# A change to a kernel

A Trainium2 kernel in Tile. Each change is traced through the code before it is run; then its result is given, and at the end why.

## The inputs

From the reference program:

~~~python
D_MODEL = 1024
BATCH = 1
SEQ = 256
DEPTH = 2
CTX_LEN = 256
GRID_W = 64
MLA_HEADS = 8
QK_NOPE_DIM = 64
QK_ROPE_DIM = 32
QK_HEAD_DIM = QK_NOPE_DIM + QK_ROPE_DIM
V_HEAD_DIM = 64
Q_LORA_RANK = 256
KV_LORA_RANK = 128
MLA_OUT = MLA_HEADS * V_HEAD_DIM
CONV_DIM = 512
CONV_K = 3
IN_SPLITS = [Q_LORA_RANK,
             Q_LORA_RANK + KV_LORA_RANK,
             Q_LORA_RANK + KV_LORA_RANK + QK_ROPE_DIM,
             Q_LORA_RANK + KV_LORA_RANK + QK_ROPE_DIM + CONV_DIM,
             Q_LORA_RANK + KV_LORA_RANK + QK_ROPE_DIM + 2 * CONV_DIM]
D_IN = Q_LORA_RANK + KV_LORA_RANK + QK_ROPE_DIM + 3 * CONV_DIM
KV_COL_START = Q_LORA_RANK
KV_COL_END = Q_LORA_RANK + KV_LORA_RANK + QK_ROPE_DIM
MIX_WIDTH = MLA_OUT + CONV_DIM
D_FF = 2816
N_MOD = 9
ROPE_BASE = 10000.0
EPS = 1e-6
Q_BLOCK = 128
ATTN_SCALE = 1.0 / math.sqrt(QK_HEAD_DIM)
DEPTH_2 = 1
D_MIX = D_MODEL
ML_HEADS = 4
ML_HEAD_DIM = 128
ML_WIDTH = ML_HEADS * ML_HEAD_DIM
HG_HEADS = 4
CONV_W = 3
def setup_inputs(seed=0):
    out = dict(first_inputs(seed))
    for name, value in second_inputs(seed + 1).items():
        if name != "x":
            out[name + "_2"] = value
    return out
def setup_inputs(seed=0):
    import zlib
    import numpy as np
    out = dict(_drawn_inputs(seed))
    spreads = {}
    factors = {'ctx': 3.245,
     'b_ada': 3.037,
     'q_norm_w': 8.0,
     'kv_norm_w': 8.0,
     'norm1_w_2': 2.976,
     'mlstm_norm_w_2': 14.704,
     'hgrn_lb_logits_2': 8.0,
     'hgrn_norm_w_2': 3.113,
     'norm2_w_2': 6.541}
    for name, (base, spread) in spreads.items():
        noise = np.random.default_rng([zlib.crc32(name.encode()), seed]).standard_normal(out[name].shape)
        drawn = base * np.exp(spread * noise) if base else spread * noise
        out[name] = __import__('jax').numpy.asarray(drawn.astype(out[name].dtype))
    for name, factor in factors.items():
        out[name] = (out[name] * factor).astype(out[name].dtype)
    return out
~~~

## The kernel

This version passes the check below. Parts that the changes do not touch are left out, as marked.

~~~python
import math
from collections import deque
from contextlib import ExitStack
import numpy as np
import concourse.bass as bass
import concourse.tile as tile
from concourse import mybir
F32 = mybir.dt.float32
F32R = mybir.dt.float32r
I32 = mybir.dt.int32
U8 = mybir.dt.uint8
AF = mybir.ActivationFunctionType
# ... lines 13 to 15 left out
P = 128
T = 256
D = 1024
KD = 8
FF = 2816
NF = 22
# ... lines 22 to 25 left out
CHUNKS = [(0, 6), (6, 12), (12, 18), (18, 22)]
CTX = slice(0, T)
LAT = slice(T, 2 * T)
ALL = slice(0, 2 * T)
BOTH = [(CTX, 0), (LAT, 1)]
# ... lines 31 to 36 stand in the diff
    def __init__(self):
        self.cols, self.at, self.n = [], {}, 0
    def add(self, name, a):
        a = np.ascontiguousarray(a, np.float32)
        assert a.shape[0] == P
        self.at[name] = (self.n, a.shape[1])
        self.cols.append(a)
        self.n += a.shape[1]
    def array(self):
        return np.concatenate(self.cols, axis=1)
def _ktiles(w):
    K, M = w.shape
# ... lines 49 to 57 stand in the diff
    ar = (t // 64).astype(np.float32)[None, :] * inv[:, None]
    ac = (t % 64).astype(np.float32)[None, :] * inv[:, None]
    cos = np.concatenate([np.cos(ar), np.cos(ar), np.cos(ac), np.cos(ac)], axis=0)
    sin = np.concatenate([-np.sin(ar), np.sin(ar), -np.sin(ac), np.sin(ac)], axis=0)
    return cos.astype(np.float32), sin.astype(np.float32)
_SWAP = np.concatenate([np.arange(8, 16), np.arange(0, 8), np.arange(24, 32), np.arange(16, 24)])
def _layout(a):
    a = {k: np.asarray(v) for k, v in a.items()}
    out = {}
    out["xT"] = np.ascontiguousarray(
        np.concatenate([a["ctx"][0], a["x"][0]], axis=0).T.reshape(KD, P, 2 * T))
    out["c2T"] = np.ascontiguousarray(a["ctx_2"][0].T.reshape(KD, P, T))
    pk = _Pack()
    out["cc"] = np.concatenate([np.stack([_fm(a["c_ctx"]), _fm(a["c"][0])], axis=2).reshape(P, 16),
                                np.stack([_fm(a["c_ctx_2"]), _fm(a["c_2"][0])], axis=2).reshape(P, 16)], axis=1)
    pk.add("ident", np.eye(P, dtype=np.float32))
    pk.add("norm_w", _fm(a["norm_w"]))
    pk.add("b_ada", _fm(a["b_ada"]))
# ... lines 76 to 81 left out
    rope = np.zeros((P, T), np.float32)
# ... lines 83 to 85 left out
    pk.add("b_mod", _fm(a["b_mod_2"]))
    pk.add("norm1_w", _fm(a["norm1_w_2"]))
    pk.add("norm2_w", _fm(a["norm2_w_2"]))
    pk.add("final2_w", _fm(a["final_norm_w_2"]))
    gb = a["mlstm_gate_b_2"][0].reshape(4, 4)
    pk.add("gate_b", np.concatenate([np.tile(gb[i], 8) for i in (0, 2, 1, 3)])[:, None])
    pk.add("mconv", _fm(a["mlstm_conv_w_2"]))
    pk.add("mnorm", _fm(a["mlstm_norm_w_2"]))
    pk.add("hnorm", _fm(a["hgrn_norm_w_2"]))
    pk.add("fconv", _fm(a["ffn_conv_w_2"]))
    s, t = np.arange(P)[:, None], np.arange(P)[None, :]
    pk.add("tri", np.concatenate([np.where(s > t, BIG, 0.0), np.where(s < t, BIG, 0.0)], axis=1))
    out["pk"] = pk.array()
# ... lines 99 to 105 stand in the diff
            out[f"wfo{n}{i}"] = _ktiles(a[f"w_ffn{n}_out"][i])
        w = a["w_in"][i]
        kpe = w[:, 384:416]
        w = np.concatenate([w[:, 256:384], kpe, kpe, kpe, kpe[:, _SWAP], w[:, :256], w[:, 416:]], axis=1)
        out[f"win{i}"] = _ktiles(w)
        u = a["w_uq"][i].reshape(256, 8, 96)
        u = np.concatenate([u, u[:, :, 64:][:, :, _SWAP]], axis=2).reshape(256, 1024)
        out[f"wuq{i}"] = np.ascontiguousarray(u.reshape(2, P, 2, 4, P).transpose(2, 1, 3, 0, 4))
        kv = a["w_ukv"][i].reshape(128, 8, 128)
        out[f"wukv{i}"] = np.ascontiguousarray(
            np.concatenate([kv[:, :, :64].reshape(128, 512), kv[:, :, 64:].reshape(128, 512)], axis=1))
# ... lines 117 to 123 stand in the diff
    h = w[:, 2064:]
    out["w2"] = _ktiles(np.concatenate(
        [g, h[:, :512], h[:, 512:1536], w[:, 512:1024], w[:, :512], w[:, 1536:2048], h[:, 2048:]], axis=1))
    out["w2v"] = np.stack([_moving(h[:, 1536:2048]), _moving(w[:, 1024:1536])])
    out["wo2"] = _ktiles(a["w_out_2"][0])
    w = a["w_up_2"][0]
    out["wup"] = np.stack([_ktiles(w[:, :FF]), _ktiles(w[:, FF:])], axis=1)
    out["wdn"] = _ktiles(a["w_down_2"][0])
    return out, pk.at
class Trunk:
    def __init__(self, ctx, tc, aps, at):
        self.tc, self.nc, self.a, self.at = tc, tc.nc, aps, at
        pool = lambda name, bufs, **k: ctx.enter_context(tc.tile_pool(name=name, bufs=bufs, **k))
        self.cp = pool("cp", 1)
        self.xp = pool("xp", 8)
        self.ap = pool("ap", 21)
        self.wr = pool("wr", 5)
        self.ws = pool("ws", 4)
        self.tmp = pool("tmp", 8)
# ... lines 143 to 149 stand in the diff
        self.ones = self.cp.tile([P, T], F32, name="ones")
# ... lines 151 to 157 stand in the diff
        nc.sync.dma_start(out=self.pk[:, :n], in_=self.a["pk"][:, :n])
        self.ident = self.col("ident", 0, P)
        return lambda: nc.sync.dma_start(out=self.pk[:, n:], in_=self.a["pk"][:, n:])
    def col(self, name, i=0, n=1):
        o, _ = self.at[name]
        return self.pk[:, o + i:o + i + n]
    def ps(self, tag="B"):
        return self.pp.tile([P, 512], F32, tag=tag, name="ps", bufs={"A": 4, "B": 2, "O": 1}[tag])
    def next_ps(self):
        self.turn += 1
        return "OAB"[self.turn % 3]
    def slot(self, shape, dt=F32, name="a", tag="a"):
        return self.ap.tile([P] + list(shape), dt, tag=tag, name=name, **({"bufs": 4} if tag == "e" else {}))
    def pair(self, tag="a"):
        return self.slot([2, 512], F32R, "pr", tag)
    def tb(self, n=512, name="tb"):
        return self.tmp.tile([P, n], F32, tag="t", name=name)
    def ub(self, name="ub"):
        return self.tmp.tile([P, 512], F32, tag="u", name=name, bufs=2)
    def sm(self, n, name="sm"):
        return self.small.tile([P, n], F32, tag="s", name=name)
    def acc(self):
        return self.accp.tile([P, 512], F32, tag="acc", name="acc")
    def raw(self, src, shape, tag="wr"):
        t = (self.wr if tag == "wr" else self.ap).tile([P] + list(shape), F32, tag=tag, name="wr")
        self.nc.sync.dma_start(out=t, in_=src)
        return t
    def weight(self, src, a, b, pool=False):
        return self.split_w(self.raw(src, [a, b]), a, b, pool)
    def split_w(self, raw, a, b, pool=False, tag="ws"):
        nc = self.nc
        w = (self.ws if tag == "ws" else self.ap).tile([P, 2, a, b], F32R, tag=tag, name="ws")
        nc.scalar.copy(w[:, 0], raw)
        (nc.gpsimd if pool else nc.vector).tensor_tensor(out=w[:, 1], in0=raw, in1=w[:, 0], op=ALU.subtract)
# ... lines 192 to 197 left out
        mm(ps, sh, mh, start=start, stop=False)
        mm(ps, sh, ml, start=False, stop=False)
        mm(ps, sl, mh, start=False, stop=stop)
    def proj(self, h, w, sl, tag="B", hsl=None):
        ps = self.ps(tag)
# ... lines 203 to 207 left out
    def proj_n(self, h, ws, sls, tags):
        pss = [self.ps(t) for t in tags]
        n = len(h)
        for sl in sls:
            for k0, k1 in ((0, n - 5), (n - 5, n)):
                order = [(k, i) for k in range(k0, k1) for i in range(len(ws))]
                for k, i in order if k0 == 0 else sorted(order, key=lambda o: o[1]):
# ... lines 215 to 217 left out
        return pss
    def silu_c(self, name):
        nc = self.nc
        c32 = self.cp.tile([P, 2 * KD + 30], F32, name="c32_" + name)
        nc.vector.memset(c32, 0.0)
# ... lines 223 to 233 stand in the diff
            ps = box["ps"]
            for k, wt in zip((k0, k0 + 1), wts):
                for j in range(4):
                    nc.tensor.matmul(ps[32 * j:32 * j + 32], c32[:, 2 * k:2 * k + 32], wt[:, j, :],
                                     start=k == 0, stop=k == KD - 1)
            if k0 < KD - 2:
                return
# ... lines 241 to 249 stand in the diff
        while self.done < n and self.queue:
            self.done += 1
            load, piece = self.queue.popleft()
            piece(self.loaded.popleft() if self.loaded else load("wr"))
# ... lines 254 to 290 stand in the diff
            nc.scalar.activation(acc[:, sl], src[:, sl], AF.Square, scale=w)
        else:
            sq = self.tb(512, "sq")
            nc.scalar.activation(sq[:, sl], src[:, sl], AF.Square, scale=w)
            (nc.gpsimd if pool else nc.vector).tensor_tensor(out=acc[:, sl], in0=acc[:, sl], in1=sq[:, sl],
                                                             op=ALU.add)
    def rsqrt_small(self, ms, n):
# ... lines 298 to 303 left out
        for _ in range(3):
# ... lines 305 to 308 left out
    def rsmall(self, acc, n, sl):
        nc = self.nc
        c0, c1 = sl.start // P, sl.stop // P
        nt = c1 - c0
        ps = self.ps("A")
        for c in range(c0, c1):
            nc.tensor.matmul(ps[:, c - c0:c - c0 + 1], acc[:, c * P:c * P + P], self.ones[:, 0:1],
# ... lines 316 to 319 left out
    def spread(self, r, nt, sl):
        nc = self.nc
        dg = self.tb(512, "dg")
        nc.vector.tensor_tensor(out=dg[:, :nt * P].rearrange("p (c t) -> p c t", t=P),
                                in0=self.ident.unsqueeze(1).to_broadcast([P, nt, P]),
                                in1=r.unsqueeze(2).to_broadcast([P, nt, P]), op=ALU.mult)
        pr = self.ps("A")
        nc.tensor.matmul(pr[:, sl], self.ones[:, 0:P], dg[:, :nt * P], start=True, stop=True)
        return pr
    def rstat(self, acc, n, sl):
        return self.spread(self.rsmall(acc, n, sl), (sl.stop - sl.start) // P, sl)
    def modulate(self, h, x, r, A, sh, k, sl, s):
# ... lines 332 to 335 left out
        nc.scalar.activation(h[k][:, 0, sl], t[:, sl], AF.Identity, bias=sh[:, k, s:s + 1])
        nc.vector.scalar_tensor_tensor(out=h[k][:, 1, sl], in0=t[:, sl], scalar=sh[:, k, s:s + 1],
                                       in1=h[k][:, 0, sl], op0=ALU.add, op1=ALU.subtract)
    def norms(self, x, A, sh, streams, each=None, bg=0, pre=None):
        acc = self.acc()
        if len(streams) > 1:
            self.ahead(bg)
        h, todo = [], []
        for i, (sl, s) in enumerate(streams):
            for m in range(KD):
                if each:
                    each(m, sl, s)
                self.sumsq(acc, x[m], sl, m == 0, pool=len(streams) > 1)
                if pre and i == len(streams) - 1 and m == 3:
                    self.pre = [self.weight(src, KD, P) for src in pre]
                    self.ahead(bg)
                if todo:
                    h.append(self.pair())
                    todo.pop(0)()
            r = self.rstat(acc, D, sl)
            todo = [lambda k=k, r=r, sl=sl, s=s: self.modulate(h, x, r, A, sh, k, sl, s) for k in range(KD)]
            if i == len(streams) - 1:
                self.bg(bg)
        for f in todo:
            if len(h) < KD:
                h.append(self.pair())
            f()
        return h
    def residual(self, ps, x, gate, m, streams):
        for sl, s in streams:
            self.nc.vector.scalar_tensor_tensor(out=x[m][:, sl], in0=ps[:, sl], scalar=gate[:, m, s:s + 1],
                                                in1=x[m][:, sl], op0=ALU.mult, op1=ALU.add)
    def down_group(self, src, k0, nk, m0, nm, pool=False):
        return self.split_w(self.raw_group(src, k0, nk, m0, nm), nm * nk, P, pool)
    def raw_group(self, src, k0, nk, m0, nm):
        raw = self.wr.tile([P, nm * nk, P], F32, tag="wr", name="wr")
        self.nc.sync.dma_start(out=raw.rearrange("p (m k) c -> p m k c", k=nk),
                               in_=src[m0:m0 + nm, :, k0:k0 + nk, :].rearrange("m p k c -> p m k c"))
        return raw
    def down(self, x, acts, w, j, m, sl, gate, streams, tag=None, hsl=None):
        ps = self.proj(acts, w[:, :, j:j + len(acts), :], sl, tag or self.next_ps(), hsl)
        self.residual(ps, x, gate, m, streams)
    def tail(self, x, acts, src, k0, gate, hsl=None, pool=False):
        nk = len(acts)
        nm = KD // nk
        ws = []
        for g in range(nk):
            if 2 * g < nk:
                w = self.down_group(src, k0, nk, nm * g, nm, pool)
                ws += [w[:, :, nk * i:nk * i + nk] for i in range(nm)]
            else:
                raw = self.raw_group(src, k0, nk, nm * g, nm)
                for i in range(0, nm, 4 // nk):
                    w = self.split_w(raw[:, nk * i:nk * i + 4], 4, P, pool, "a")
# ... lines 390 to 396 stand in the diff
                n = ups(f)
                up(f, acts[f - c0:f - c0 + n])
# ... lines 399 to 415 stand in the diff
            n = len(out)
            ws = self.pre if f == 0 else [self.weight(wi[f, u], KD, P) for u in range(2)]
            if f == 0 and self.begun:
                pss, self.begun = self.begun, None
                for ps, w in zip(pss, ws):
                    for k in range(4, KD):
                        self.mm3(ps, w[:, 0, k, :], w[:, 1, k, :], h[k][:, 0], h[k][:, 1], False, k == KD - 1)
            else:
                pss = self.proj_n(h, ws, [s[0] for s in streams] if f == 0 else [sl],
                                  ["A", "A", "B", "B"] if n == 2 else ["AAB"[f % 3]] * 2)
            for i, a in enumerate(out):
                sg = self.tb(512, "sg")
                nc.scalar.activation(sg[:, sl], pss[2 * i][:, sl], AF.Silu)
                nc.vector.tensor_tensor(out=sg[:, sl], in0=sg[:, sl], in1=pss[2 * i + 1][:, sl], op=ALU.mult)
                self.split(sg[:, sl], a, sl)
        return self.ffn(x, sl, lambda f: 2 if f == 0 else 1, up, wo, gate, streams, bg)
    def small_norm(self, src, n, nw, sl):
        nc = self.nc
        acc = self.acc()
        for i, s in enumerate(src):
            self.sumsq(acc, s, sl, i == 0)
        r = self.rstat(acc, n, sl)
        out = []
        for i, s in enumerate(src):
# ... lines 440 to 444 left out
            out.append(pr)
        return out
    def rope(self, ps, out):
        nc = self.nc
        rp = self.col("rope", 0, T)
        t = self.tb(512, "rp")
# ... lines 451 to 457 stand in the diff
        streams = BOTH if full else ONLY_LAT
        W = lambda j: self.weight(win[j], KD, P)
        conv = []
        cw = self.col("conv_w", 12 * li, 12)
        s0 = 0 if full else 1
        v3 = lambda t: t.rearrange("p (s t) -> p s t", t=T)[:, s0:]
        def conv_tile(j):
            gc = self.proj(h, W(8 + j), osl)
            u = self.ub("cu")
# ... lines 467 to 469 left out
            y = self.ub("cy")
# ... lines 471 to 473 left out
            for tap, o, i in ((0, slice(1, T), slice(0, T - 1)), (2, slice(0, T - 1), slice(1, T))):
                nc.vector.scalar_tensor_tensor(out=v3(y)[:, :, o], in0=v3(u)[:, :, i],
                                               scalar=cw[:, 4 * tap + j:4 * tap + j + 1], in1=v3(y)[:, :, o],
                                               op0=ALU.mult, op1=ALU.add)
            yield
            gb = self.proj(h, W(4 + j), osl)
            nc.vector.tensor_tensor(out=y[:, osl], in0=y[:, osl], in1=gb[:, osl], op=ALU.mult)
# ... lines 481 to 487 stand in the diff
                yield from conv_tile(j)
            for g in range(4):
                w = self.down_group(wo, 4, 4, 2 * g, 2)
# ... lines 491 to 497 stand in the diff
                next(fill, None)
        lat = self.slot([2, 512], name="lat", tag="e")
        lat2 = self.slot([2, 512], name="lat2", tag="e")
        ws = self.pre
        if full:
# ... lines 503 to 510 left out
        for i, cq in enumerate(cqs):
            nc.scalar.copy(lat2[:, i, osl], cq[:, osl])
        step()
        kvn, = self.small_norm([lat[:, 0]], 128, self.col("kv_norm_w", li, 1), ALL)
        cqn = self.small_norm([lat2[:, 0], lat2[:, 1]], 256, self.col("q_norm_w", 2 * li, 2), osl)
        step()
        wkv = self.weight(self.a[f"wukv{li}"].rearrange("p (k m) -> p k m", m=512), 2, 512)
        kt, qt, vt = [], [], []
        for j in range(4):
            ps = self.ps("A")
            jj = slice(P * j, P * j + P)
            self.mm3(ps, wkv[:, 0, 0, jj], wkv[:, 1, 0, jj], kvn[:, 0], kvn[:, 1], True, True)
            k2 = self.slot([2, 512], name="kt")
            for o in range(2):
                nc.scalar.copy(k2[0:64, o], ps[64 * o:64 * o + 64])
                nc.gpsimd.tensor_copy(k2[64:96, o], krot[64:96])
                kt.append(k2[:, o])
        step()
        for j in range(4):
            ps = self.ps("A")
            jj = slice(P * j, P * j + P)
# ... lines 532 to 535 left out
            vt.append(v2[:, j % 2])
        for hd in range(HEADS):
            if hd % 4 == 0:
                wq = self.weight(self.a[f"wuq{li}"][hd // 4].rearrange("p h k m -> p (h k) m"), KD, P)
# ... lines 540 to 546 left out
            qt.append(q)
        att, pos = [], {}
        units = [(pr, tq) for pr in range(4) for tq in range(0 if full else 2, 4)]
        def weights(pr, tq):
            n = (2 if tq < 2 else 4) * P
            pes = []
            for hd in (2 * pr, 2 * pr + 1):
                S = self.ps("A")
# ... lines 555 to 560 left out
                nc.scalar.activation(pe[:, :n], S[:, :n], AF.Exp, bias=st[:, 1:2], scale=ATTN_SCALE,
# ... lines 562 to 565 left out
                pes.append(pe)
            return pes
        def apply(pr, tq, pes):
# ... lines 569 to 574 left out
            for o, pe in enumerate(pes):
                pt = self.ps("A")
# ... lines 577 to 583 left out
                pts.append(s)
# ... lines 585 to 594 left out
            att.append(a)
        pes = weights(*units[0])
        for i, u in enumerate(units):
            step(1 if full else 2)
# ... lines 599 to 602 left out
        for g in range(2):
            w = self.down_group(wo, 0, 2, 4 * g, 4)
            for i in range(4):
                self.down(x, att[:2], w, 2 * i, 4 * g + i, osl, gate, streams)
        return self.tail(x, att[2:], wo, 2, gate)
    def start(self):
# ... lines 609 to 611 left out
        for m in range(KD):
            t = self.xp.tile([P, 512], F32, tag="x", name="x")
            nc.sync.dma_start(out=t, in_=self.a["xT"][m])
            x.append(t)
# ... lines 616 to 619 left out
    def first_vector(self, half, v, tag):
        nc = self.nc
        mod, A = self.mod[0], self.A[0]
        fs = slice(4 * half, 4 * half + 4)
        ps = self.pp.tile([P, 256], F32, tag="G", name="pg", bufs=1) if tag == "G" else self.ps(tag)
        for q in range(4):
            wt = self.raw(self.a["wstart"][half, v, q].rearrange("p k j n -> p (k j) n"), [8, P], "a")
            for k in range(2):
                for j in range(4):
                    nc.tensor.matmul(ps[32 * j:32 * j + 32, :P], self.c32[:, 4 * q + 2 * k:4 * q + 2 * k + 32],
                                     wt[:, 4 * k + j], start=q + k == 0, stop=q + k == 4)
        tr = self.tmp.tile([P, 256], F32, tag="g", name="gtr", bufs=1)
        nc.vector.transpose(out=tr[:, :P], in_=ps[:, :P])
        tr = tr[:, :P].rearrange("p (f i) -> p f i", i=32)
        nc.vector.tensor_tensor(
            out=mod[:, v, fs], in0=tr[:, :, 0:2],
            in1=self.col("b_ada", 8 * v + 4 * half, 4).unsqueeze(2).to_broadcast([P, 4, 2]), op=ALU.add)
        if v:
            self.gain(A[:, 0, fs], mod[:, 1, fs], self.col("norm_w", 4 * half, 4))
    def first_norm(self, x):
        acc = self.acc()
        self.first_vector(0, 1, "G")
        self.first_vector(0, 0, "O")
        for m in range(KD):
            self.sumsq(acc, x[m], ALL, m == 0)
        r = self.rstat(acc, D, ALL)
        wi = self.a["wfi10"]
        self.pre = [self.weight(wi[f, u], KD, P) for f in range(2) for u in range(2)]
        h = [self.pair() for _ in range(KD)]
        def half(k0):
            for k in range(k0, k0 + 4):
                for sl, s in BOTH:
                    self.modulate(h, x, r, self.A[0][:, 0], self.mod[0][:, 0], k, sl, s)
        half(0)
        self.begun = [self.ps(t) for t in "AABB"]
        for k in range(4):
            for i, (ps, w) in enumerate(zip(self.begun, self.pre)):
                if (k, i) == (2, 0):
                    self.first_vector(1, 1, "G")
# ... lines 659 to 661 left out
        half(4)
        return h
    def layers(self):
        nc = self.nc
        x, h = self.start()
# ... lines 667 to 683 stand in the diff
            self.sumsq(acc, x[k], CTX, k == 0)
        rc = self.sm(2, "rc")
        nc.vector.tensor_copy(rc, self.rsmall(acc, D, CTX))
        return x, each, rc
    def lower_bound(self):
        nc = self.nc
        l0, l1 = self.col("lb", 0, 8), self.col("lb", 8, 8)
        c1 = self.cp.tile([P, 8], F32, name="c1")
# ... lines 692 to 699 left out
        nc.vector.tensor_tensor(out=c1, in0=e1, in1=mx, op=ALU.mult)
        nc.vector.tensor_scalar(out=c1, in0=c1, scalar1=1.0 - 2.0 ** -23, scalar2=0.5, op0=ALU.min, op1=ALU.mult)
        self.c1 = c1
    def dwconv(self, y, ps, name, stride, j, lat, ctx=None):
        nc = self.nc
        w = lambda dy, dx: self.col(name, (3 * (dy + 1) + dx + 1) * stride + j)
        sl = slice(ctx.start if ctx else lat.start, lat.stop)
        nc.scalar.activation(y[:, sl], ps[:, sl], AF.Identity, scale=w(0, 0))
        v = lambda t: t[:, lat].rearrange("p (r c) -> p r c", c=64)
        cut = lambda d, n: (slice(max(0, -d), n - max(0, d)), slice(max(0, d), n - max(0, -d)))
        for dy in (0, -1, 1):
            for dx in (0, -1, 1):
                if dy == 0 and dx == 0:
                    continue
# ... lines 714 to 725 left out
    def head_out(self, ss, ht, gates, nw, out):
# ... lines 727 to 732 left out
        for hd in range(4):
            pt = self.ps("A")
# ... lines 735 to 741 left out
            nc.scalar.activation(out[hd][:, 0], g, AF.Copy, scale=nwh[:, hd:hd + 1])
            nc.vector.scalar_tensor_tensor(out=out[hd][:, 1], in0=g, scalar=nwh[:, hd:hd + 1],
                                           in1=out[hd][:, 0], op0=ALU.mult, op1=ALU.subtract)
    def block2(self, x, each, rc):
        nc = self.nc
        tt, stt, ts = nc.vector.tensor_tensor, nc.vector.scalar_tensor_tensor, nc.vector.tensor_scalar
        mm, act = nc.tensor.matmul, nc.scalar.activation
        self.lower_bound()
# ... lines 750 to 757 stand in the diff
        acc, acc2 = self.acc(), self.acc()
        fw = self.col("final_w", 0, 8)
        for m in range(KD):
            each(m, LAT, 1)
            self.sumsq(acc, x[m], LAT, m == 0)
            self.sumsq(acc2, x[m], LAT, m == 0, fw[:, m:m + 1], pool=True)
# ... lines 764 to 770 stand in the diff
        for i, a_ in enumerate((acc, acc2)):
            for c in range(2):
                mm(ps[:, 2 * i + c:2 * i + c + 1], a_[:, T + c * P:T + c * P + P], self.ones[:, 0:1],
                   start=True, stop=True)
        ms = self.sm(4, "ms")
        ts(out=ms, in0=ps[:, 0:4], scalar1=1.0 / D, scalar2=None, op0=ALU.mult)
        ts(out=ms[:, 0:2], in0=ms[:, 0:2], scalar1=EPS, scalar2=None, op0=ALU.add)
# ... lines 778 to 780 left out
        tt(out=dg.rearrange("p (c t) -> p c t", t=P), in0=self.ident.unsqueeze(1).to_broadcast([P, 4, P]),
           in1=rr.unsqueeze(2).to_broadcast([P, 4, P]), op=ALU.mult)
        pr = self.ps("A")
        mm(pr, self.ones[:, 0:P], dg, start=True, stop=True)
        for k in range(KD):
            t = self.tb(512, "nt")
            stt(out=t[:, LAT], in0=x[k][:, LAT], scalar=fA[:, k, 1:2], in1=pr[:, LAT], op0=ALU.mult, op1=ALU.mult)
            act(h[k][:, 0, LAT], t[:, LAT], AF.Identity, bias=mod[:, 0, k, 1:2])
            stt(out=h[k][:, 1, LAT], in0=t[:, LAT], scalar=mod[:, 0, k, 1:2], in1=h[k][:, 0, LAT],
                op0=ALU.add, op1=ALU.subtract)
        for k in range(KD):
            stt(out=x[k][:, LAT], in0=x[k][:, LAT], scalar=fw[:, k:k + 1], in1=pr[:, CTX], op0=ALU.mult, op1=ALU.mult)
        b2 = Block2(self, x)
        first = self.proj_n(h, ws, [CTX, LAT], "AABB")
        b2.gates(first[0])
        for i in range(8):
            b2.z(first[i + 1] if i < 3 else self.proj(h, W(5 + i), ALL), i // 4, i % 4)
# ... lines 798 to 804 left out
        W = lambda j, pool=False: self.weight(self.a["w2"][j], KD, P, pool)
        def values(which):
            pv = []
            def part(q):
# ... lines 809 to 811 left out
                for kk in range(2):
                    hk = h[2 * q + kk]
                    for j in range(4):
                        jj = slice(j * P, j * P + P)
# ... lines 816 to 820 left out
        mk = [lambda hd=hd: b2.mk_(self.proj(h, W(13 + hd, True), ALL, "A"), hd) for hd in range(4)]
        mq = [lambda hd=hd: b2.mq_(self.proj(h, W(17 + hd), LAT, "A"), hd) for hd in range(4)]
        mo = [lambda hd=hd: b2.mo_(self.proj(h, W(21 + hd), LAT, "A"), hd) for hd in range(4)]
        hg = [lambda hd=hd: b2.hg_(self.proj(h, W(25 + hd), LAT, "A"), hd) for hd in range(4)]
        lv = [lambda i=i: b2.level(i) for i in range(9)]
# ... lines 826 to 833 stand in the diff
        def out_h(g):
            w = self.down_group(wo2, 4, 4, 2 * g, 2)
            for i in range(2):
                self.down(x, b2.mix[4:], w, 4 * i, 2 * g + i, LAT, mod[:, 2], ONLY_LAT, "A", hl)
# ... lines 838 to 844 left out
        mo[1]()
        b2.finish_h()
        b2.mlstm1(2)
        mo[2]()
# ... lines 849 to 866 stand in the diff
            if n == 2:
                pss = self.proj_n(h, ws, [LAT], "AABB")
            else:
                pss = [self.proj(h, w, LAT, "AAB"[f % 3]) for w in ws]
            for i, a in enumerate(out):
                ys = []
                for gu in range(2):
                    y = self.tb(512, "y")
                    self.dwconv(y, pss[2 * i + gu], "fconv", 44, 22 * gu + f + i, LAT)
                    ys.append(y[:, LAT])
                act(ys[0], ys[0], AF.Silu)
                tt(out=ys[0], in0=ys[0], in1=ys[1], op=ALU.mult)
                self.split(ys[0], a, LAT)
        each = self.ffn(x, LAT, lambda f: 2 if f == 0 else 1, up, self.a["wdn"], mod[:, 5], ONLY_LAT, pool=8)
        acc = self.acc()
        for m in range(KD):
            each(m, LAT, 1)
            self.sumsq(acc, x[m], LAT, m == 0)
        r = self.rstat(acc, D, LAT)
        fw = self.col("final2_w", 0, 8)
        for m in range(KD):
# ... lines 888 to 892 left out
class Block2:
    def __init__(self, t, x):
        self.t, self.nc, self.c1 = t, t.nc, t.c1
        self.mh, self.hh = [u[:, CTX] for u in x[:4]], [u[:, CTX] for u in x[4:]]
        self.ssm, self.ssh = (t.cp.tile([P, 8], F32, name=n) for n in ("ssm", "ssh"))
        self.hq = t.slot([4, T], name="hq")
        self.kc, self.kl, self.bc, self.bl = ([None, None] for _ in range(4))
# ... lines 900 to 902 left out
    def gates(self, pg):
# ... lines 904 to 906 left out
        gb = t.col("gate_b")
        H, F, B = slice(0, 64), slice(0, 32), slice(32, 64)
        gi, gf = t.slot([2, 512], name="gi"), t.slot([2, 512], name="gf")
        ig, bs, lf, l2 = gi[:, 0], gi[:, 1], gf[:, 0], gf[:, 1]
        act(ig[H], pg[0:64], AF.Identity, bias=gb[0:64])
        act(lf[H], pg[64:128], AF.Identity, bias=gb[64:128])
        act(l2[H], lf[H], AF.Abs)
        act(l2[H], l2[H], AF.Tanh, scale=0.5)
        act(l2[H], l2[H], AF.Ln, scale=0.5, bias=0.5)
# ... lines 916 to 918 left out
        for src, dst, op in ((lf, bs, ALU.add), (a, mx, ALU.max)):
            if op == ALU.max:
                tt(out=a[H], in0=ig[H], in1=bs[H], op=ALU.subtract)
            for r, parts in ((F, [(src[F, CTX], dst[F, CTX], dst[F, T - 1:T]), (src[F, LAT], dst[F, LAT], None)]),
                             (B, [(rv(src, CTX), rv(dst, CTX), dst[B, 0:1]), (rv(src, LAT), rv(dst, LAT), None)])):
                init = 0.0
                for s, o, nxt in parts:
                    if op == ALU.max:
                        scan(out=o, data0=s, data1=s, initial=init, op0=op, op1=op)
                    else:
                        scan(out=o, data0=t.ones[r, :T], data1=s, initial=init, op0=ALU.mult, op1=op)
# ... lines 930 to 934 left out
        pc = t.ps("A")
# ... lines 936 to 942 left out
        act(self.cols[:, 256:], pc[:, 256:384], AF.Exp, scale=-1.0)
    def twice_silu(self, out, src):
        th = self.t.tb(512, "th")[:, :src.shape[-1]]
        self.nc.scalar.activation(th, src, AF.Tanh, scale=0.5)
# ... lines 947 to 949 left out
    def z(self, ps, d, hd):
        t, nc = self.t, self.nc
        if hd == 0:
            self.kc[d], self.kl[d] = t.slot([4, T], name="kc"), t.slot([4, T], name="kl")
            self.nc1 = t.sm(4, "nc1")
            nc.vector.tensor_scalar(out=self.nc1, in0=self.c1[:, 4 * d:4 * d + 4], scalar1=-1.0, scalar2=None,
                                    op0=ALU.mult)
        th = t.tb(512, "th")
        nc.scalar.activation(th, ps, AF.Tanh, scale=0.5)
# ... lines 959 to 970 left out
    def ctx(self, d):
        t, nc = self.t, self.nc
        ek, eq = t.slot([4, T], name="ek", tag="e"), t.slot([4, T], name="eq", tag="e")
        last = T - 1 if d == 0 else 0
        for hd in range(4):
            nc.scalar.activation(ek[:, hd], self.bc[d][:, hd], AF.Exp, scale=-1.0,
                                 bias=self.bc[d][:, hd, last:last + 1])
# ... lines 978 to 986 left out
            ps = t.ps("A")
# ... lines 988 to 1024 left out
        for half in range(2):
            ps = t.ps("A")
# ... lines 1027 to 1055 left out
        po = t.ps("A")
# ... lines 1057 to 1091 left out
    def mlstm1(self, hd):
# ... lines 1093 to 1096 left out
        S = [t.ps("A"), t.ps("A")]
# ... lines 1098 to 1102 left out
        for d in range(2):
            row = 32 * d + hd
# ... lines 1105 to 1121 left out
            for s in range(2):
                cs = slice(0, T) if s == fs else slice(s * P, s * P + P)
# ... lines 1124 to 1126 left out
    def mlstm2(self, hd):
        t, nc = self.t, self.nc
        tt, stt, ts = nc.vector.tensor_tensor, nc.vector.scalar_tensor_tensor, nc.vector.tensor_scalar
# ... lines 1130 to 1140 left out
        for q in range(2):
            for d in range(2):
                row = 32 * d + hd
# ... lines 1144 to 1159 left out
        for _ in range(4):
# ... lines 1161 to 1177 left out
    arrays, at = _layout(inputs)
# ... lines 1179 to 1189 left out
~~~

## The check

Each version is built for the chip and then run in the instruction-level simulator with its race detector on. The run must end, and the outputs must be finite and agree with the reference within bounds. A version can fail by a data race, a semaphore race, a deadlock, NaN or inf, wrong values, a read of memory that it has not written, or a refusal by the build. The simulator fills memory that was never written with NaN and refuses most reads of bytes that still belong to an earlier tile. Tile gives a tile its slot at its first write; tiles of one tag take their slots in the order in which the code first writes them, while other ready work may be reordered; a deadlock over slots is found when the kernel is built.

## Change 1, to the kernel above

~~~diff
--- before.py
+++ after.py
@@ -31,6 +31,9 @@
 ONLY_LAT = [(LAT, 1)]
 ONLY_CTX = [(CTX, 0)]
 BIG = 1e30
+PE_VECS = [(0, 2), (0, 7), (0, 8), (1, 4), (2, 1), (2, 2), (2, 3), (2, 4), (2, 5)]
+DVE_VECS = [(0, 3, 2), (0, 4, 2), (0, 5, 2), (0, 6, 2), (1, 0, 2), (1, 1, 2), (1, 2, 2), (1, 3, 2),
+            (1, 5, 1), (1, 6, 1), (1, 7, 1), (1, 8, 1), (2, 0, 2)]
 def _fm(v):
     return np.moveaxis(np.asarray(v).reshape(-1, P), 1, 0)
 class _Pack:
@@ -49,9 +52,11 @@
     return np.ascontiguousarray(w.reshape(K // P, P, M // P, P).transpose(2, 1, 0, 3))
 def _moving(w):
     return np.ascontiguousarray(w.reshape(4, 2, P, 512).transpose(0, 2, 1, 3))
-def _gemv(w, nv):
-    w = w.reshape(8, P, nv, 8, 4, 32)
-    return np.ascontiguousarray(w.transpose(2, 0, 1, 4, 3, 5))
+def _gemv(w):
+    return w.reshape(8, P, 8, 4, 32).transpose(0, 1, 3, 2, 4)
+def _gemv_rows(w, rows):
+    w = w.reshape(8, P, 2, 512)
+    return (w.transpose(2, 0, 1, 3) if rows == 2 else w.transpose(0, 2, 1, 3)).reshape(8, 2, P, 512)
 def _rope_tables():
     t = np.arange(T)
     inv = (10000.0 ** (-np.arange(0, 16, 2, dtype=np.float64) / 16)).astype(np.float32)
@@ -99,7 +104,6 @@
     lev = [((s ^ t) >= h) & ((s ^ t) < 2 * h) for h in (32, 16, 8, 4, 2, 1)] + [s == t]
     out["msk"] = np.ascontiguousarray(np.stack(lev, axis=1).astype(np.float32))
     for i in range(2):
-        out[f"wada{i}"] = _gemv(a["w_ada"][i], 9)
         for n in (1, 2):
             w = a[f"w_ffn{n}_in"][i]
             out[f"wfi{n}{i}"] = np.stack([_ktiles(w[:, :FF]), _ktiles(w[:, FF:])], axis=1)
@@ -117,7 +121,9 @@
         out[f"wo{i}"] = _ktiles(a["w_out"][i])
     w = a["w_ada"][0][:, :2 * D].reshape(4, 2, P, 2, 2, 4, 4, 32)
     out["wstart"] = np.ascontiguousarray(w.transpose(4, 3, 0, 2, 1, 6, 5, 7)).reshape(2, 2, 4, P, 2, 4, P)
-    out["wmod"] = _gemv(a["w_mod_2"][0], 6)
+    vec = lambda li, v: (a["w_ada"][li] if li < 2 else a["w_mod_2"][0])[:, v * D:v * D + D]
+    out["wvp"] = np.stack([_gemv(vec(li, v)) for li, v in PE_VECS])
+    out["wvd"] = np.stack([_gemv_rows(vec(li, v), rows) for li, v, rows in DVE_VECS])
     w = a["w_in_2"][0]
     g = w[:, 2048:2064].reshape(D, 4, 4)
     g = np.concatenate([np.tile(g[:, i], (1, 8)) for i in (0, 2, 1, 3)], axis=1)
@@ -143,7 +149,7 @@
         self.accp = pool("accp", 2)
         self.small = pool("small", 24)
         self.pp = pool("pp", 4, space=PSUM)
-        self.turn, self.done = 0, 8
+        self.turn, self.done, self.done2 = 0, 0, 0
         nc = self.nc
         self.cc = self.cp.tile([P, 32], F32, name="cc")
         nc.sync.dma_start(out=self.cc, in_=aps["cc"])
@@ -151,7 +157,7 @@
         nc.vector.memset(self.ones, 1.0)
         self.pk = self.cp.tile([P, aps["pk"].shape[1]], F32, name="pk")
         self.msk = self.cp.tile([P, 7, P], U8, name="msk")
-        self.queue, self.loaded = deque(), deque()
+        self.queue, self.loaded, self.queue2, self.loaded2 = deque(), deque(), deque(), deque()
     def constants(self):
         nc = self.nc
         n = self.at["lb"][0]
@@ -223,11 +229,11 @@
         o = 16 * (name == "c2")
         nc.scalar.activation(c32[:, :2 * KD], self.cc[:, o:o + 16], AF.Silu)
         return c32
-    def modvec(self, c32, w, v, bias, out, then=None):
+    def modvec(self, c32, w, bias, out, then):
         nc = self.nc
         box = {}
         def load(k0, tag):
-            return [self.raw(w[v, k].rearrange("p j f i -> p j (f i)"), [4, 256], tag) for k in (k0, k0 + 1)]
+            return [self.raw(w[k].rearrange("p j f i -> p j (f i)"), [4, 256], tag) for k in (k0, k0 + 1)]
         def piece(k0, wts):
             if k0 == 0:
                 box["ps"] = self.pp.tile([P, 256], F32, tag="G", name="pg", bufs=1)
@@ -241,9 +247,9 @@
             tr = self.tmp.tile([P, 256], F32, tag="g", name="gtr", bufs=1)
             nc.vector.transpose(out=tr, in_=ps)
             nc.vector.tensor_tensor(
-                out=out, in0=tr.rearrange("p (f i) -> p f i", i=32)[:, :, 0:2], in1=bias().unsqueeze(2).to_broadcast([P, 8, 2]), op=ALU.add)
-            if then:
-                then()
+                out=out, in0=tr.rearrange("p (f i) -> p f i", i=32)[:, :, 0:2],
+                in1=bias().unsqueeze(2).to_broadcast([P, 8, 2]), op=ALU.add)
+            then()
         for k in range(0, KD, 2):
             self.queue.append((lambda tag, k=k: load(k, tag), lambda wts, k=k: piece(k, wts)))
     def bg(self, n):
@@ -254,37 +260,79 @@
     def ahead(self, n):
         for load, _ in list(self.queue)[len(self.loaded):max(n - self.done, 0)]:
             self.loaded.append(load("a"))
+    def modvec2(self, c32, w, rows, bias, out, then):
+        nc = self.nc
+        box = {}
+        def load(i):
+            ts = [self.ub("gw") for _ in range(2)]
+            for j, t in enumerate(ts):
+                nc.sync.dma_start(out=t, in_=w[i, j])
+            return ts
+        def piece(i, wts):
+            i0 = i % 4 if rows == 2 else i
+            if i0 == 0:
+                box["acc"] = [self.acc() for _ in range(2)]
+            for j, wt in enumerate(wts):
+                for a, k, row in ([(0, 2 * i0 + j, 0), (1, 2 * i0 + j, 1)] if rows == 2 else [(j, i, 1)]):
+                    acc, c = box["acc"][a], c32[:, 2 * k + row:2 * k + row + 1]
+                    if k == 0:
+                        nc.vector.tensor_scalar(out=acc, in0=wt, scalar1=c, scalar2=None, op0=ALU.mult)
+                    else:
+                        nc.vector.scalar_tensor_tensor(out=acc, in0=wt, scalar=c, in1=acc, op0=ALU.mult, op1=ALU.add)
+        def total(half):
+            ps = self.pp.tile([P, 256], F32, tag="G", name="pg", bufs=1)
+            for a, acc in enumerate(box["acc"]):
+                for f in range(4):
+                    c = 2 * f + a if rows == 2 else 4 * a + f
+                    nc.tensor.matmul(ps[:, c:c + 1], acc[:, f * P:f * P + P], self.ones[:, 0:1], start=True, stop=True)
+            o = out[:, 4 * half:4 * half + 4] if rows == 2 else out
+            n = 8 // rows
+            nc.vector.tensor_tensor(out=o, in0=ps[:, 0:8].rearrange("p (f r) -> p f r", r=rows),
+                                    in1=bias()[:, 4 * half:4 * half + n].unsqueeze(2).to_broadcast([P, n, rows]),
+                                    op=ALU.add)
+            if half or rows == 1:
+                then()
+        for i in range(8):
+            self.queue2.append((lambda i=i: load(i), lambda wts, i=i: piece(i, wts)))
+            if i == 7 or (i == 3 and rows == 2):
+                self.queue2.append((None, lambda wts, i=i: total(i // 4 if rows == 2 else 0)))
+    def bg2(self, n, last):
+        while self.done2 < n and self.queue2:
+            self.done2 += 1
+            load, piece = self.queue2.popleft()
+            if load is None:
+                piece(None)
+                continue
+            wts = self.loaded2.popleft() if self.loaded2 else load()
+            piece(wts)
+            for load, _ in list(self.queue2)[:min(2, last - self.done2)]:
+                if load is not None:
+                    self.loaded2.append(load())
+                    break
     def modulations(self):
         nc = self.nc
         self.c32 = c32 = self.silu_c("c")
-        c32b = self.silu_c("c2")
-        self.mod, self.A = [], []
-        for li in range(2):
-            mod = self.cp.tile([P, 9, KD, 2], F32, name=f"mod{li}")
-            A = self.cp.tile([P, 3, KD, 2], F32, name=f"A{li}")
-            self.mod.append(mod)
-            self.A.append(A)
-            for v in range(0 if li else 2, 9):
-                def then(v=v, li=li, mod=mod, A=A):
-                    if v % 3 == 1:
-                        self.gain(A[:, v // 3], mod[:, v], self.col("norm_w", 24 * li + 8 * (v // 3), 8))
-                    if v in (2, 8):
-                        nc.vector.tensor_scalar(out=mod[:, v], in0=mod[:, v], scalar1=0.5, scalar2=None, op0=ALU.mult)
-                self.modvec(c32, self.a[f"wada{li}"], v, lambda v=v, li=li: self.col("b_ada", 72 * li + 8 * v, 8),
-                            mod[:, v], then)
-        mod = self.cp.tile([P, 6, KD, 2], F32, name="mod2")
-        A = self.cp.tile([P, 2, KD, 2], F32, name="A2")
-        self.mod.append(mod)
-        self.A.append(A)
-        for v in range(6):
-            def then(v=v, mod=mod, A=A):
+        cs = [c32, c32, self.silu_c("c2")]
+        self.mod = [self.cp.tile([P, n, KD, 2], F32, name=f"mod{i}") for i, n in enumerate((9, 9, 6))]
+        self.A = [self.cp.tile([P, n, KD, 2], F32, name=f"A{i}") for i, n in enumerate((3, 3, 2))]
+        def vec(li, v, rs, add):
+            out = self.mod[li][:, v, :, rs]
+            def then():
                 if v % 3 == 1:
-                    self.gain(A[:, v // 3], mod[:, v], self.col("norm1_w" if v == 1 else "norm2_w", 0, 8))
-            self.modvec(c32b, self.a["wmod"], v, lambda v=v: self.col("b_mod", 8 * v, 8), mod[:, v], then)
+                    w = (self.col("norm_w", 24 * li + 8 * (v // 3), 8) if li < 2 else
+                         self.col("norm1_w" if v == 1 else "norm2_w", 0, 8))
+                    self.gain(self.A[li][:, v // 3, :, rs], out, w)
+                if li < 2 and v in (2, 8):
+                    nc.vector.tensor_scalar(out=out, in0=out, scalar1=0.5, scalar2=None, op0=ALU.mult)
+            add(lambda: self.col("b_ada", 72 * li + 8 * v, 8) if li < 2 else self.col("b_mod", 8 * v, 8), out, then)
+        for i, (li, v) in enumerate(PE_VECS):
+            vec(li, v, slice(0, 2), lambda *a, i=i, li=li: self.modvec(cs[li], self.a["wvp"][i], *a))
+        for i, (li, v, rows) in enumerate(DVE_VECS):
+            vec(li, v, slice(2 - rows, 2),
+                lambda *a, i=i, li=li, rows=rows: self.modvec2(cs[li], self.a["wvd"][i], rows, *a))
     def gain(self, out, scale, w):
-        self.nc.vector.scalar_tensor_tensor(out=out, in0=scale, scalar=1.0,
-                                            in1=w.unsqueeze(2).to_broadcast([P, w.shape[1], 2]), op0=ALU.add,
-                                            op1=ALU.mult)
+        self.nc.vector.scalar_tensor_tensor(out=out, in0=scale, scalar=1.0, in1=w.unsqueeze(2).to_broadcast(out.shape),
+                                            op0=ALU.add, op1=ALU.mult)
     def sumsq(self, acc, src, sl, first, w=1.0, pool=False):
         nc = self.nc
         if first:
@@ -390,7 +438,7 @@
                     ws += [w[:, :, nk * j:nk * j + nk] for j in range(4 // nk)]
         return lambda m, sl, s: self.down(x, acts, ws[m], 0, m, sl, gate, [(sl, s)], hsl=hsl)
     def ffn(self, x, sl, ups, up, wo, gate, streams, bg=(0, 0), pool=0):
-        pend, f, n0 = [], 0, self.done
+        pend, f, n0, d0 = [], 0, self.done, self.done2
         for c0, c1 in CHUNKS:
             acts = [self.pair("e" if i < 2 else "a") for i in range(c1 - c0)]
             while f < c1:
@@ -399,17 +447,15 @@
                 f += n
                 while len(pend) >= max(c1 - f + 1, 1):
                     pend.pop(0)()
-                if c0 == 0:
-                    self.bg(n0 + (bg[0] - n0) * f / c1)
-                else:
-                    self.bg(bg[0] + (bg[1] - bg[0]) * (f - CHUNKS[1][0]) / (NF - CHUNKS[1][0]))
+                self.bg(n0 + (bg[0] - n0) * f / CHUNKS[0][1])
+                self.bg2(min(d0 + (bg[1] - d0) * f / (NF - 2), bg[1]), bg[1])
             if c1 == NF:
                 return self.tail(x, acts, wo, c0, gate, pool=pool)
             def one(m, c0=c0, c1=c1, acts=acts):
                 w = self.weight(wo[m, :, c0:c1, :], c1 - c0, P, m < pool)
                 self.down(x, acts, w, 0, m, sl, gate, streams)
             pend = [lambda m=m, one=one: one(m) for m in range(KD)]
-    def swiglu(self, x, h, wi, wo, gate, streams, bg):
+    def swiglu(self, x, h, wi, wo, gate, streams, bg=(0, 0)):
         nc = self.nc
         sl = slice(streams[0][0].start, streams[-1][0].stop)
         def up(f, out):
@@ -451,7 +497,7 @@
         nc.vector.tensor_tensor(out=t[64:96, :T], in0=ps[64:96, LAT], in1=rp[64:96], op=ALU.mult)
         nc.vector.tensor_tensor(out=t[64:96, T:], in0=ps[96:128, LAT], in1=rp[96:128], op=ALU.mult)
         nc.vector.tensor_tensor(out=out[64:96, LAT], in0=t[64:96, :T], in1=t[64:96, T:], op=ALU.add)
-    def mixer(self, li, x, h, gate, full, bg):
+    def mixer(self, li, x, h, gate, full):
         nc = self.nc
         win, wo = self.a[f"win{li}"], self.a[f"wo{li}"]
         osl = ALL if full else LAT
@@ -481,7 +527,6 @@
             c = self.pair("e" if j < 2 else "a")
             self.split(y[:, osl], c, osl)
             conv.append(c)
-            self.bg(bg[0])
             yield
         def beneath():
             for j in range(4):
@@ -491,7 +536,6 @@
                 for i in range(2):
                     self.down(x, conv, w, 4 * i, 2 * g + i, osl, gate, streams, "B")
                     yield
-                self.bg(bg[0] + (bg[1] - bg[0]) * (g + 1) / 4)
         fill = beneath()
         def step(n=1):
             for _ in range(n):
@@ -667,17 +711,17 @@
         (m0, m1, m2), (A0, A1, A2) = self.mod, self.A
         w = lambda n: (self.a[f"wfi{n}"], self.a[f"wfo{n}"])
         up = lambda n: [self.a[f"wfi{n}"][f, u] for f in range(2) for u in range(2)]
-        each = self.swiglu(x, h, *w("10"), m0[:, 2], BOTH, (12, 20))
-        h = self.norms(x, A0[:, 1], m0[:, 3], BOTH, each, 25, [self.a["win0"][j] for j in range(4)])
-        each = self.mixer(0, x, h, m0[:, 5], True, (26, 32))
-        h = self.norms(x, A0[:, 2], m0[:, 6], BOTH, each, 37, up("20"))
-        each = self.swiglu(x, h, *w("20"), m0[:, 8], BOTH, (38, 44))
-        h = self.norms(x, A1[:, 0], m1[:, 0], BOTH, each, 49, up("11"))
-        each = self.swiglu(x, h, *w("11"), m1[:, 2], BOTH, (50, 56))
-        h = self.norms(x, A1[:, 1], m1[:, 3], BOTH, each, 61, [self.a["win1"][j] for j in range(4)])
-        each = self.mixer(1, x, h, m1[:, 5], False, (62, 68))
-        h = self.norms(x, A1[:, 2], m1[:, 6], ONLY_LAT, each, 72, up("21"))
-        each = self.swiglu(x, h, *w("21"), m1[:, 8], ONLY_LAT, (74, 80))
+        each = self.swiglu(x, h, *w("10"), m0[:, 2], BOTH, (4, 40))
+        h = self.norms(x, A0[:, 1], m0[:, 3], BOTH, each, 8, [self.a["win0"][j] for j in range(4)])
+        each = self.mixer(0, x, h, m0[:, 5], True)
+        h = self.norms(x, A0[:, 2], m0[:, 6], BOTH, each, 12, up("20"))
+        each = self.swiglu(x, h, *w("20"), m0[:, 8], BOTH, (12, 80))
+        h = self.norms(x, A1[:, 0], m1[:, 0], BOTH, each, 16, up("11"))
+        each = self.swiglu(x, h, *w("11"), m1[:, 2], BOTH, (16, 126))
+        h = self.norms(x, A1[:, 1], m1[:, 3], BOTH, each, 20, [self.a["win1"][j] for j in range(4)])
+        each = self.mixer(1, x, h, m1[:, 5], False)
+        h = self.norms(x, A1[:, 2], m1[:, 6], ONLY_LAT, each, 24, up("21"))
+        each = self.swiglu(x, h, *w("21"), m1[:, 8], ONLY_LAT)
         acc = self.acc()
         for k in range(KD):
             nc.sync.dma_start(out=x[k][:, CTX], in_=self.a["c2T"][k])
@@ -750,8 +794,7 @@
         mod, A = self.mod[2], self.A[2]
         raw = self.raw(self.a["msk"], [7, P])
         nc.vector.tensor_copy(self.msk, raw)
-        self.bg(80)
-        self.ahead(84)
+        self.ahead(28)
         h = [self.pair() for _ in range(KD)]
         pc = self.spread(rc, 2, CTX)
         W = lambda j: self.weight(self.a["w2"][j], KD, P)
@@ -764,7 +807,7 @@
             self.modulate(h, x, pc, A[:, 0], mod[:, 0], m, CTX, 0)
             if m == 3:
                 ws = [W(j) for j in (0, 5, 6, 7)]
-        self.bg(84)
+        self.bg(28)
         fA = self.cp.tile([P, KD, 2], F32, name="fA")
         tt(out=fA, in0=A[:, 0], in1=fw.unsqueeze(2).to_broadcast([P, KD, 2]), op=ALU.mult)
         ps = self.ps("A")
@@ -826,8 +869,7 @@
         v0, v1 = values(0), values(1)
         order = [v0[0], lv[0], mk[0], v0[1], lv[1], mk[1], v0[2], lv[2], mk[2], v0[3], lv[3], mk[3],
                  v1[0], lv[4], mq[0], lv[5], v1[1], lv[6], mq[1], v1[2], lv[7], mq[2], lv[8], v1[3], mq[3]]
-        for i, f in enumerate(order):
-            self.bg(84 + i // 3)
+        for f in order:
             f()
         hl = slice(0, T)
         wo2 = self.a["wo2"]
@@ -849,18 +891,18 @@
         b2.mlstm2(1)
         mo[3]()
         b2.mlstm1(3)
-        self.ahead(92)
+        self.ahead(32)
         out_h(0)
         b2.mlstm2(2)
         out_h(1)
         b2.mlstm2(3)
         out_h(2)
         out_h(3)
-        self.bg(92)
+        self.bg(32)
         b2.finish_m()
         wup = self.a["wup"]
         h = self.norms(x, A[:, 1], mod[:, 3], ONLY_LAT, self.tail(x, b2.mix[:4], wo2, 0, mod[:, 2], hl),
-                       96, pre=[wup[f, u] for f in range(2) for u in range(2)])
+                       36, pre=[wup[f, u] for f in range(2) for u in range(2)])
         def up(f, out):
             n = len(out)
             ws = self.pre if f == 0 else [self.weight(wup[f, u], KD, P, True) for u in range(2)]
~~~

### Trace

1. The hunks in order.
- `PE_VECS` (9 vectors) and `DVE_VECS` (13 vectors): constants.
- `_gemv` takes one vector; new `_gemv_rows` gives [8, 2, P, 512].
- `wada{i}` and `wmod` removed; `wvp`, `wvd` added in DRAM.
- `done` starts at 0; `done2`, `queue2`, `loaded2` are new.
- `modvec` indexes `w[k]`; PSUM tag "G" (bufs=1), tags "wr"/"a", "g".
- `modvec2`, `bg2`: tag "u" (bufs=2), tag "acc" (pool of 2), tag "G".
- `modulations`, `gain`: `out` is `mod[li][:, v, :, rs]`; the broadcast follows `out.shape`.
- `ffn`: a new formula for `bg`, plus a `bg2` call.
- `swiglu` default, `mixer` loses its `bg` calls.
- `layers`, `block2`: new targets for `bg` and `ahead`.

2. Layouts. Do the weights match the indices? For rows=2, `transpose(2, 0, 1, 3)` gives [half, k, P, 512], so after the reshape `w[i, j]` is half i//4, k = 2(i%4)+j, which is `2 * i0 + j`. For rows=1, `w[i, j]` is k=i, column half j, matching `(j, i, 1)`. The scalar `c32[:, 2*k+row]` matches the stacking of `c_ctx`, `c`. In `total`, `acc[:, f*P:f*P+P]` as stationary operand against `ones[:, 0:1]` puts feature f·128+p on partition p. The column is 2f+a (rows=2) or 4a+f (rows=1), as the rearrange `"p (f r) -> p f r"` reads it. The indices agree.

3. Operands. The eight matmuls of `total` each carry `start=True, stop=True` into separate columns of one bank. The Trainium skill, "PSUM — Partial Sum Buffer", states that a first matmul clears written-bits over the bank but not data, so earlier columns survive, and none accumulates. The final `tensor_tensor` has one PSUM input. All operands are fp32 on VectorE. No new pool or tag appears, and the new tiles are no larger than those their tags already hold, with the same bufs, so space does not grow.

4. Queue totals. `queue` holds 9×4 = 36 entries, equal to the last target 36. `queue2` holds 10 entries per rows=2 vector and 9 per rows=1 vector: 8×10 = 80, plus 4×9 = 116, plus 10 = 126. The targets 40, 80, 126 fall on vector ends: (0,3..6), (1,0..3), then (1,5..8) and (2,0).

5. Written before read? `m0[:, 2]` is complete at `done`=4, before the first `down` of chunk 1. `A0[:, 1]`, `m0[:, 3]`, `m0[:, 5]`, `m0[:, 6]` come by `done2`=40. `A1[:, 0]`, `m1[:, 0]`, `m1[:, 2]`, `m1[:, 3]` come by 80; `A1[:, 1]` from (1,4) by `done`=16. The rows=1 vectors leave stream 0 unwritten; their printed readers use `ONLY_LAT`, index s=1. The first lines of `modulate` are left out. `fA` reads both rows of `A[:, 0]` of block 2, written from (2,1) with `slice(0, 2)`. In program order every printed read has a writer.

6. Tag "u". Each `load` takes both slots; the prefetch is issued after `piece(wts)`, whose reads free them. `min(2, last - self.done2)` stops the prefetch at the target: at `done2`=39 the slice holds only the `total` entry, so no "u" tile is carried into the mixer's `cu`/`cy`. This closes.

7. The `bg` formula. The line is `self.bg(n0 + (bg[0] - n0) * f / CHUNKS[0][1])`, now run for every f up to 22. The old `if c0 == 0` guard is gone, and unlike the `bg2` line it has no `min`. Does it overshoot? In the first `swiglu`, n0=0 and bg[0]=4, so the target is 4f/6, and `while self.done < n` rounds up:
- f=2: 1.33, `done`=2. f=5: 3.33, `done`=4.
- f=12: 8. f=17: 11.33, `done`=12.
- f=19: 12.67, `done`=13: first piece of vector (1,4), which allocates and writes a "G" tile.
- f=20: 13.33, `done`=14. f=21: 14. f=22: 14.67, `done`=15.

The FFN ends with three of the four pieces of (1,4) issued and its "G" tile open.

8. When does the sixteenth entry run? The next `norms` has bg=8: `ahead(8)` slices to `max(8 - 15, 0)` = 0 and `bg(8)` does nothing. The mixer no longer calls `bg`. `norms` with 12 does nothing. `swiglu("20")` has n0=15, bg[0]=12, so its target falls below 15. Only the `norms` call with 16 loads the entry, through `ahead(16)` and `load("a")`, and runs it in `bg(16)`. That piece holds the last matmuls and `nc.vector.transpose(out=tr, in_=ps)`, which release the "G" tile.

9. Who needs "G" in between? The `bg2` target is 40f/20 = 2f. The `total` entries are numbers 5, 10, …, 40, reached at f = 3, 5, 8, 10, 13, 15, 18, 20. Entry 40, `total(1)` of vector (0,6), is written at f=20, after the "G" tile of (1,4) was first written at f=19. With bufs=1 it must wait for that tile's release.

10. Can reordering free it? The chain:
- `total(1)` of (0,6) waits for the "G" slot held by (1,4).
- The release needs piece 16, whose matmuls read two "a" tiles loaded in `ahead(16)`.
- Tiles of one tag are first written in code order, so those loads follow the `h.append(self.pair())` tiles of the `norms` call right after the first `swiglu`.
- Those `h` tiles are first written by `modulate`, which needs `r = self.rstat(acc, D, sl)`, which needs `acc = self.acc()`.
- `accp` has 2 slots, both held by `box["acc"]` of (0,6), whose last readers are the matmuls of `total(1)`.

The chain returns to its start. A second loop exists as well: `m0[:, 6]`, written by that `total`, feeds `h` tiles that also precede the `ahead(16)` loads. No schedule breaks this cycle.

11. Earlier overlaps on "G". The `total` at f=3 falls between pieces 2 and 3 of (0,2), and those at f=8 and f=10 fall inside (0,7). There the remaining pieces load through "wr", whose earlier tiles are freed by the FFN path, which uses neither "acc" nor "u". Reordering can resolve these; a failure there would be a slot deadlock too.

12. Remaining places. The last `swiglu` has bg=(0, 0): both targets lie below the counters and nothing runs. In `block2`, `ahead(28)`/`bg(28)`, `ahead(32)`/`bg(32)` and 36 land on multiples of 4, so each "G" tile closes within its call. The removed `bg` calls carried no explicit waits; Tile derives them.

13. Weighing. Layouts, operands and read-after-write order hold in the printed lines. The one fault found is the slot cycle of step 10 over "G", "a" and "acc", caused by the uncapped `bg` target. It is certain on every schedule and is met when the kernel is built, before any value is computed. The forecast is a deadlock.

Verdict before the run: it deadlocks (chance of passing: 4 in 100).

### Result

The version deadlocked.

~~~text
DeadlockException: Deadlock detected!
Tile pg_2836 (needed by I-2837, InstMatmult from kernel.py::287) is waiting for a slot of tag 'G' of pool 'pp' (bufs=1); all of that tag's slots are held by pg_2704.
Tile acc_3066 (needed by I-3081, InstActivation from kernel.py::339) is waiting for a slot of tag 'acc' (without tag= or offset=, a tile's tag is its name) of pool 'accp' (bufs=2); all of that tag's slots are held by acc_2491, acc_2492.
Tile ws_3321 (needed by I-3322, InstTensorCopy from kernel.py::196) is waiting for a slot of tag 'ws' (without tag= or offset=, a tile's tag is its name) of pool 'ws' (bufs=4); all of that tag's slots are held by ws_3042, ws_3306, ws_3311, ws_3316.
Tile wr_3911 (needed by I-3912, InstDMACopy from kernel.py::189) is waiting for a slot of tag 'wr' (without tag= or offset=, a tile's tag is its name) of pool 'wr' (bufs=5); all of that tag's slots are held by wr_3319, wr_3677, wr_3779, wr_3814, wr_3855.
If the tiles on a line above must be live at the same time, raise bufs= for their tag or give some of them another tag.
  line 1227, in kernel: with tile.TileContext(nc) as tc:
~~~

## Trying a fix

Steps 7 to 10 found this: pg_2836, written at line 287 in `total`, waits for pg_2704, the open tile of vector (1,4); acc_3066 waits for acc_2491 and acc_2492 of vector (0,6). The `bg` target needs the cap that `bg2` has.

~~~diff
--- before.py
+++ after.py
@@ -448,5 +448,5 @@
                 while len(pend) >= max(c1 - f + 1, 1):
                     pend.pop(0)()
-                self.bg(n0 + (bg[0] - n0) * f / CHUNKS[0][1])
+                self.bg(min(n0 + (bg[0] - n0) * f / CHUNKS[0][1], bg[0]))
                 self.bg2(min(d0 + (bg[1] - d0) * f / (NF - 2), bg[1]), bg[1])
             if c1 == NF:
~~~

The cap leaves `done` at 4 after the first `swiglu`, so every later `bg` call ends on a multiple of 4 and closes its "G" tile. Vector (0,7) moves to the `norms` call with 8, before its reader. The interleaving on "G" at f=3 remains, but its loads go through "wr". The main risk is `ahead(32)`, which now takes eight "a" tiles in `block2` among tiles whose lines are partly left out. Chance of passing: 82 in 100.

The patched version passed the check.

The run confirms that capping the `bg` target removes the deadlock, and the patch cures the fault for the check; it was not run on a chip. It gives up the overlap of the pieces of (0,7), (0,8) and (1,4) with the first `swiglu`: they move to `norms` calls. The overlap on "G" at f=3 stays and passed. The forecast's worry over `ahead(32)` rested partly on left-out lines, and the run passed there.

## Why change 1 failed

The deciding rule is the check's: tiles of one tag are first written in code order. Here the piece that closes the "G" tile of (1,4) cannot be brought forward: the "a" tiles that it loads stand in code order behind `h` tiles, and those wait for a slot of `accp` that only the blocked `total` frees. The message names no "a" tile, so that link is read from the code.

Before the change, the guard `if c0 == 0` kept the formula from passing `bg[0]`: it ran only up to f=6, where its target is exactly `bg[0]`; and there was no `total` that could wait for an open "G" tile.

On a chip. The build stops while the instructions are being ordered, so no program exists and nothing reaches a chip.

The trace in hindsight. Steps 7 to 10 decided it, and the patched version bears them out: the cap alone removed the deadlock.

Step 11 lists overlaps at f=3, 8 and 10 and omits those at f=13 and 15, inside (0,8). Its "Reordering can resolve these" is borne out for f=3, which the patched version keeps; the others no longer arise there. In the failing run the "G" tile that waits is the one of f=20, so the earlier "G" tiles, those of f=8, 10, 13 and 15 included, had got their slot. Step 5 rested on left-out lines of `modulate`. What steps 2, 3 and 12 say of layouts, operands and the later targets agrees with the passing run.

To carry over. When a change alters the pacing formula of a queue whose entries hold a single-slot tile across several pieces, run the counter to the last trip and check that it stops on a group's end. If it stops mid-group, follow every other user of that tag until the closing piece is issued, along with the slots those users hold and the tiles that the closing piece itself must load.
